# A change to a kernel

A Trainium2 kernel in raw Bass. Each change is traced through the code before it is run; then its result is given, and at the end why.

## The inputs

From the reference program:

~~~python
D_MODEL = 1024
BATCH = 1
SEQ = 256
DEPTH = 2
GRID_W = 64
NA_HEADS = 8
NA_HEAD_DIM = 64
NA_WIDTH = NA_HEADS * NA_HEAD_DIM
NA_WIN_ROWS = 8
NA_WIN_COLS = 16
NA_COL_BLOCK = NA_WIN_COLS
NA_KEY_COL_BLOCK = 2 * NA_WIN_COLS
DIFF_HEADS = 4
DIFF_HEAD_DIM = 64
DIFF_QK_WIDTH = DIFF_HEADS * 2 * DIFF_HEAD_DIM
DIFF_V_WIDTH = DIFF_HEADS * 2 * DIFF_HEAD_DIM
MLA_HEADS = 8
MLA_NOPE_DIM = 64
MLA_ROPE_DIM = 32
MLA_V_DIM = 64
MLA_Q_RANK = 384
MLA_KV_RANK = 256
MLA_WIDTH = MLA_HEADS * MLA_V_DIM
N_BRANCH = 3
BRANCH_WIDTH = 512
D_IN = 3 * NA_WIDTH + 2 * DIFF_QK_WIDTH + DIFF_V_WIDTH + MLA_Q_RANK + MLA_KV_RANK + MLA_ROPE_DIM + N_BRANCH * D_MODEL
D_FF = -(-8 * D_MODEL // (3 * 256)) * 256
ROPE_THETA = 500000.0
DIFF_ROT_DIM = DIFF_HEAD_DIM // 4
Q_BLOCK = 128
DN_ALPHA = (2 * DEPTH) ** 0.25
DN_BETA = (8 * DEPTH) ** -0.25
LN_EPS = 1e-5
RMS_EPS = 1e-6
CHUNK = 128
N_HEADS = 8
N_KV_HEADS = 2
HEAD_DIM = 64
GQA_GROUP = N_HEADS // N_KV_HEADS
SG_HEADS = 8
CONV_W = 3
def setup_inputs(seed=0):
    out = dict(first_inputs(seed))
    for name, value in second_inputs(seed + 1).items():
        if name != "x":
            out[name + "_2"] = value
    return out
def setup_inputs(seed=0):
    import zlib
    import numpy as np
    out = dict(_drawn_inputs(seed))
    spreads = {}
    factors = {'b_gate': 8.0,
     'na_rpb': 8.0,
     'diff_subln_g': 8.0,
     'mla_q_norm_g': 8.0,
     'mla_kv_norm_g': 8.0,
     'w_mla_qb': 3.157,
     'k_norm_g_2': 2.686,
     'sg_norm_g_2': 3.865,
     'conv_b_2': 3.826}
    for name, (base, spread) in spreads.items():
        noise = np.random.default_rng([zlib.crc32(name.encode()), seed]).standard_normal(out[name].shape)
        drawn = base * np.exp(spread * noise) if base else spread * noise
        out[name] = __import__('jax').numpy.asarray(drawn.astype(out[name].dtype))
    for name, factor in factors.items():
        out[name] = (out[name] * factor).astype(out[name].dtype)
    return out
~~~

## The kernel

This version passes the check below. Parts that the changes do not touch are left out, as marked.

~~~python
from contextlib import ExitStack
from collections import defaultdict, namedtuple
from itertools import chain
import math
import concourse.bass as bass
from concourse import mybir
F32 = mybir.dt.float32
F32R = mybir.dt.float32r
BF16 = mybir.dt.bfloat16
ALU = mybir.AluOpType
ACT = mybir.ActivationFunctionType
AX = mybir.AxisListType
P = 128
S = 256
D = 1024
DEPTH = 2
RING = 3
SPLIT = 4
PIECE = 2048
FF = 2816
FC = 256
NSTEP = FF // FC
NA_W, DIFF_W = 1536, 1536
MLA_Q, MLA_KV, MLA_R = 384, 256, 32
# ... lines 25 to 30 left out
C = NA_W
WINDOWS = (0, 8, 24, 32)
SBUF = (
# ... lines 34 to 43 left out
SEMS = (
# ... lines 45 to 50 left out
    "dve_step", "act_step", "pool_step",
    "moments", "rstd",
    "normed",
    "x_sq", "x_root", "qk_sq", "qk_root", "vv_sq", "vv_root", "out_sq", "out_root",
# ... lines 55 to 68 stand in the diff
        super().__init__(int)
    def up(self, name, n=1):
        self[name] += n
        return self[name]
def ffn_names(b, L, lag):
    seq = [((b, L, "up", c), (PIECE, PIECE)) for c in range(lag)]
    for c in range(lag, NSTEP):
        seq += [((b, L, "up", c), (PIECE, PIECE)), ((b, L, "dn", c - lag), (PIECE,))]
    return seq + [((b, L, "dn", c), (PIECE,)) for c in range(NSTEP - lag, NSTEP)]
def hidden_blocks(m, c):
    if c % 3 < 2:
        return [x[:, c % 3 * 2:c % 3 * 2 + 2, :] for x in (m.aTh, m.aTl)]
    return [x[:, 0:2, :] for x in (m.bTh, m.bTl)]
# ... lines 82 to 89 stand in the diff
        seq += [((1, L, "q", j), (3 * 384,)) for j in range(2)]
        seq += [((1, L, "kv", j), (2 * 512,)) for j in range(2)]
        seq += [((1, L, "b", 0, j), (PIECE,)) for j in range(2)]
        seq += [((1, L, "g", 1, j), (PIECE, PIECE)) for j in range(2)]
        seq += [((1, L, "b", 1, j), (PIECE,)) for j in range(2)]
        seq += [((1, L, "g", 2, j), (PIECE, PIECE)) for j in range(2)]
# ... lines 96 to 98 left out
    for L in range(DEPTH):
# ... lines 100 to 103 left out
def by_columns(ap):
    return ap.rearrange("p (r w c) -> p w r c", r=4, w=4)
def columns(ap):
    return ap.rearrange("p (w r c) -> p w r c", r=4, w=4)
def spread(ap, shape, axis=1):
    return ap.unsqueeze(axis).broadcast_to(shape)
def build(nc, t, out):
    first, after, call, size = {}, {}, {}, []
    for name, pieces in gemm_names():
        first[name], after[name], call[name] = len(size), len(size) + len(pieces), len(call) + 1
        size += pieces
    with ExitStack() as ctx:
        sb = [ctx.enter_context(nc.sbuf_tensor(name, shape, dt)) for name, shape, dt in SBUF]
        ps = ctx.enter_context(nc.psum_tensor("ps", [P, 8, 512], F32))
# ... lines 118 to 123 stand in the diff
        k = Kernel(nc, t, out, m, s, (s.raw0, s.raw1, s.raw2), (s.free0, s.free1, s.free2), size, first, after, call,
                   {}, [], {})
        tensor_program(k)
        sync_program(k)
# ... lines 128 to 130 left out
def sync_program(k):
    SP, t, m, s = k.nc.sync, k.t, k.m, k.s
    n = Count()
    def load_piece(src, kts, width, src2=None):
        i = n["piece"]
        slot = i % RING
        dst = m.raw[:, slot, 0:kts * width].rearrange("p (k w) -> p k w", k=kts)
        if src2 is not None:
            parts = [(dst[:, :, 0:width // 2], src), (dst[:, :, width // 2:width], src2)]
        elif kts > 1:
            h = (kts + 1) // 2
            parts = [(dst[:, 0:h], src[:, 0:h]), (dst[:, h:kts], src[:, h:kts])]
        else:
            h = width // 2
            parts = [(dst[:, :, 0:h], src[:, :, 0:h]), (dst[:, :, h:width], src[:, :, h:width])]
        if i >= RING:
            SP.wait_ge(s.w_lo, i - RING + 1)
        for d, a in parts:
            SP.dma_start(d, a).then_inc(k.raws[slot], 16)
        n.up("piece")
# ... lines 151 to 172 left out
    def out_of_psum(name):
        for th in range(2):
            bank, nth = k.bank[name, th]
            SP.wait_ge(k.free[bank], nth)
# ... lines 177 to 179 left out
    for L in range(DEPTH):
        w1 = t["w_in"][L].rearrange("(k p) n -> p k n", p=P)
        def load_cols(c0, width):
            for kt in (0, 4):
                load_piece(w1[:, kt:kt + 4, c0:c0 + width], 4, width)
        def load_gates(i):
            for j in range(2):
                load_cols(PROJ + i * D + j * 512, 512)
# ... lines 188 to 198 stand in the diff
        for w, k0 in enumerate(WINDOWS):
            for r in range(4):
                p0 = r % 2 * 64 + k0
                SP.dma_start(m.rpb[32 * r:32 * r + 32, 2 * w:2 * w + 2, :, P:S],
                             m.proj[p0:p0 + 32, r // 2, 1024:1536].rearrange("p (a b e) -> p a b e", a=2, b=2)).then_inc(s.windows_in, 16)
        load_cols(MLA_COL + MLA_Q, MLA_KV + MLA_R)
# ... lines 205 to 213 left out
        SP.dma_start(m.vec[:, 0:D], t["b_gate"][L:L + 1, 2 * D:3 * D].broadcast_to([P, D])).then_inc(s.gate_b2, 16)
# ... lines 215 to 223 left out
        SP.dma_start(m.vec[:, 0:D], t["ln1_g"][L:L + 1, :].broadcast_to([P, D])).then_inc(s.ln_in, 16)
        SP.dma_start(m.vec[:, D:2 * D], t["ln1_b"][L:L + 1, :].broadcast_to([P, D])).then_inc(s.ln_in, 16)
# ... lines 226 to 230 left out
        SP.dma_start(m.vec[:, 0:D], t["ln_g"][L + 1:L + 2, :].broadcast_to([P, D])).then_inc(s.vec, 16)
        SP.dma_start(m.vec[:, D:2 * D], t["ln_b"][L + 1:L + 2, :].broadcast_to([P, D])).then_inc(s.vec, 16)
    for L in range(DEPTH):
        w2 = t["w_in_2"][L].rearrange("(k p) n -> p k n", p=P)
        for c0 in (0, 512, VV2, U2):
# ... lines 236 to 247 left out
    for th in range(2):
# ... lines 249 to 251 left out
def pool_program(k):
    PO, t, m, s = k.nc.gpsimd, k.t, k.m, k.s
    n = Count()
    def rsqrt(sem, dst, hv, mul, eps, out=None):
        PO.wait_ge(sem, n.up(sem.name))
        PO.tensor_scalar(dst, dst, mul, eps, ALU.mult, ALU.add).then_inc(s.pool_step, 1)
        PO.wait_ge(s.pool_step, n.up("step"))
        PO.tensor_tensor(dst, dst, hv, ALU.pow).then_inc(out or s.rstd, 1)
    def rsqrt_moment(th):
        PO.wait_ge(s.moments, n.up("moments"))
        dst = m.small[:, th:th + 1]
        PO.tensor_scalar(dst, m.mv[:, th, 1:2], 1.0, LN_EPS, ALU.mult, ALU.add).then_inc(s.pool_step, 1)
        PO.wait_ge(s.pool_step, n.up("step"))
        PO.tensor_tensor(dst, dst, m.half[:, 0:1], ALU.pow).then_inc(s.rstd, 1)
    def rows(o, w):
        return m.small[:, o:o + w], m.half[:, 0:w]
    PO.wait_ge(s.init, 1)
    for th in range(2):
# ... lines 270 to 272 left out
    def rope_tables(L):
# ... lines 274 to 276 left out
        else:
            PO.dma_start(m.cw, t["conv"][0]).then_inc(s.conv_w, 16)
        for i in range(2):
            gain = m.brow[:, i * 64:i * 64 + 64].rearrange("p (a z d) -> p a z d", a=2, z=2)
            for j in range(2):
                for th in range(2):
                    angle = m.rope[:, th, 48 + 32 * j:80 + 32 * j].rearrange("p (a d) -> p a d", a=2)
                    c0 = D + 768 + i * 128 + j * 64
# ... lines 285 to 288 left out
    for L in range(DEPTH):
        PO.dma_start(m.pcol[:, 0:6], t["pcol1"][L]).then_inc(s.lay, 16)
        PO.dma_start(m.lamc[:], t["lamc"][L:L + 1, :].broadcast_to([P, 2])).then_inc(s.lay, 16)
        PO.dma_start(m.gate[:, 0, 0:256], t["lam"][L:L + 1, :].broadcast_to([P, 256])).then_inc(s.lay, 16)
        PO.wait_ge(s.lay, 64 * (L + 1))
        PO.wait_ge(s.normed, 8 * L + 4)
        PO.dma_start(m.vec[:], t["b_gate"][L:L + 1, 0:2 * D].broadcast_to([P, 2 * D])).then_inc(s.gate_b, 16)
# ... lines 296 to 298 left out
        if L + 1 < DEPTH:
            PO.wait_ge(s.negm, 24 * L + 8)
# ... lines 301 to 308 left out
    for L in range(DEPTH):
# ... lines 310 to 318 left out
        for th in range(2):
            rsqrt(s.x_sq, *rows(28 + th, 1), 1.0 / D, RMS_EPS, out=s.x_root)
        if L + 1 < DEPTH:
            PO.wait_ge(s.conv_sum, 2 * NSTEP * (L + 1))
            PO.dma_start(m.cw, t["conv"][L + 1]).then_inc(s.conv_w, 16)
def tensor_program(k):
    PE, m, s = k.nc.tensor, k.m, k.s
    ps = m.ps
    n = Count()
    def gemm(name, kts, outs, width, stat, first=True, last=True, toff=0, ths=(0, 1), parts=None, before=None):
# ... lines 329 to 334 left out
        for th in ths:
            kt = 0
            for i, c in enumerate(kts):
# ... lines 338 to 343 left out
                for j in range(c):
# ... lines 345 to 352 left out
                    for b, o in enumerate(outs(th)):
                        mm = PE.matmul(o, al, hi[:, j, b], start=False, stop=last and j == c - 1 and i == len(kts) - 1)
                    kt += 1
                    if th == 0 and i == len(kts) - 1 and j == c - 1:
                        mm.then_inc(s.th0_sum, 1)
# ... lines 358 to 364 stand in the diff
                slot, j, end = (i0 + kt // 4) % SPLIT, kt % 4, kt == 7
                before(pair, kt)
# ... lines 367 to 373 stand in the diff
                        PE.matmul(ps[:, b, 0:S], lo, m.xTh[:, kt], start=False, stop=False)
                        mm = PE.matmul(ps[:, b, 0:S], hi, m.xTl[:, kt], start=False, stop=end)
                        continue
                    if not end:
                        PE.matmul(ps[:, b, :], hi, m.xT[:, kt], start=kt == 0, stop=False)
                    mm = PE.matmul(ps[:, b, 0:S], lo, m.xTh[:, kt], start=False, stop=False)
                    if end:
                        mm = PE.matmul(ps[:, b, :], hi, m.xT[:, kt], start=False, stop=True)
                if pair == 0 and end:
                    mm.then_inc(s.th0_sum, 1)
                if pair == 1 and j == 3:
                    mm.then_inc(s.w_used, 1)
                    n.up("pieces")
# ... lines 387 to 390 left out
    xT, aT, bT = (m.xTh, m.xTl), (m.aTh, m.aTl), (m.bTh, m.bTl)
# ... lines 392 to 397 left out
        for kt in range(4):
# ... lines 399 to 401 left out
    def turn_x(th, n4, ready=None):
        if ready:
            bank, nth = k.bank[ready, th]
            PE.wait_ge(k.free[bank], nth)
# ... lines 406 to 408 left out
    def x_ready(th, kt):
        if kt in (0, 4):
# ... lines 411 to 419 left out
    def half(name, th, kts, width, stat, toff=0, before=None):
        i0, b = k.first[name], next_bank(name, th)
        o, kt = ps[:, b, 0:width], 0
        for i, count in enumerate(kts):
            hi, lo = [x[:, (i0 + i) % SPLIT, 0:count * width].rearrange("p (k w) -> p k w", k=count)
                      for x in (m.whi, m.wlo)]
            if th == 0:
                PE.wait_ge(s.w_lo, i0 + i + 1)
            for j in range(count):
                if before:
                    before(th, kt)
                ah, al = [x[:, toff + kt, th * P:(th + 1) * P] for x in stat]
                end = j == count - 1 and i == len(kts) - 1
                PE.matmul(o, ah, hi[:, j, :], start=kt == 0, stop=False)
                PE.matmul(o, ah, lo[:, j, :], start=False, stop=False)
                mm = PE.matmul(o, al, hi[:, j, :], start=False, stop=end)
                kt += 1
                if th == 0 and end:
                    mm.then_inc(s.th0_sum, 1)
                if th == 1 and j == count - 1:
                    mm.then_inc(s.w_used, 1)
                    n.up("pieces")
                if end:
                    k.halves.append((name, th))
                yield width
    def chunk(name, kts, width, stat, toff=0, before=None):
        return chain(*[half(name, th, kts, width, stat, toff, before) for th in range(2)])
    def mark(point):
        k.seen[point] = (n["pieces"], len(k.halves))
    def out_of_psum(name):
        for th in range(2):
            bank, nth = k.bank[name, th]
            PE.wait_ge(k.free[bank], nth)
    def filler(stage, steps, share):
        def fill(*point, rest=False):
            taken = 0
            while rest or taken < share:
                width = next(steps, None)
                if width is None:
                    break
                taken += width
            mark(stage + point)
        return fill
    def turn_pair(g0, g, q, kk):
        if g0 + g:
            PE.wait_ge(s.qk_out, g0 + g)
        for j, c in enumerate((q, kk)):
            for th in range(2):
                mm = PE.transpose(ps[:, 6, j * S + th * P:j * S + (th + 1) * P], m.proj[:, th, c:c + P], m.ident[:])
        mm.then_inc(s.qk_turned, 1)
    def score_pair(g0, h0, g):
        PE.wait_ge(s.qk_out, g0 + g + 1)
        if h0 + g:
            PE.wait_ge(s.exped, h0 + 2 * g)
        for th in range(2):
            for j in range(2):
                qk = m.qk[64 * j:64 * j + 64, g % 2, :]
                mm = PE.matmul(ps[:, 3 + j, th * S:(th + 1) * S], qk[:, th * P:(th + 1) * P], qk[:, S:2 * S], start=True,
# ... lines 478 to 494 stand in the diff
        PE.wait_ge(s.probs_in, p0 + i + 1)
        if p0 + i:
            PE.wait_ge(s.probs_out, p0 + i)
        for half in range(2):
            mm = PE.transpose(ps[:, 5, half * P:(half + 1) * P], m.prob[:, buf, half, 0:P], m.ident[:])
# ... lines 500 to 516 left out
        for kt in range(2):
# ... lines 518 to 524 left out
        for kt in range(2):
# ... lines 526 to 530 left out
    used, banks = [0, 0, 0], []
# ... lines 532 to 538 left out
    def bank_free(b):
        PE.wait_ge(k.free[b], used[b])
    def next_bank(name, th):
        b = banks.pop(0) if banks else n.up("halves") % 3
        if used[b]:
            PE.wait_ge(k.free[b], used[b])
# ... lines 545 to 549 left out
        for _ in range(count):
            PE.transpose(ps[:, 0, 0:P], m.ident[:], m.ident[:])
    identity_products(9)
    for L in range(DEPTH):
        def cols(*name):
            return chunk((1, L, *name), (4, 4), 512, xT)
        def branch(i, j, stat, before=None):
            return chunk((1, L, "b", i, j), (4,), 512, stat, before=before)
        if not L:
            for n4, count in ((0, 4), (1, 18)):
                turn_x(0, n4)
                identity_products(count)
        def x_ready_turn(th, kt):
            x_ready(th, kt)
# ... lines 564 to 589 stand in the diff
            fill(g, 2)
            if g:
                turn_windows(p0, 2 * g - 1, (2 * g - 1) % 4)
            fill(g, 3)
# ... lines 594 to 597 left out
        fill(5, 0, rest=True)
        g0, h0 = n.up("groups", 4) - 4, n.up("heads", 8) - 8
# ... lines 600 to 602 left out
        for i, width in enumerate(cols("g", 0, 0)):
            if i in (4, 9, 15):
                mark((1, L, "df", "pre", i))
            if i == 4:
                PE.wait_ge(s.latent_out, 2 * L + 2)
                PE.wait_ge(s.exped, h0)
# ... lines 609 to 616 left out
        def pairs_ready(m0):
            def ready(th, kt):
# ... lines 619 to 621 left out
        steps = [cols("g", 0, 1)]
# ... lines 623 to 625 left out
        fill = filler((1, L, "df"), chain(*steps), 1500)
        fill(0, 0)
        for g in range(5):
# ... lines 629 to 641 left out
            if g:
                PE.wait_ge(s.probs_out, p0 + g)
                PE.wait_ge(s.pair_out, m_na + 4)
                if y0 + g - 1:
                    PE.wait_ge(s.heads_out, y0 + g - 1)
# ... lines 647 to 652 left out
        fill(5, 0, rest=True)
        g0, h0 = n.up("groups", 8) - 8, n.up("heads", 8) - 8
        p0, m0 = n.up("probs", 8) - 8, n.up("pairs", 4) - 4
        def turn_latent(h):
            PE.wait_ge(s.qk_out, g0 + h)
# ... lines 658 to 660 left out
            mm.then_inc(s.qk_turned, 1)
        PE.wait_ge(s.rotated, 2 * L + 2)
        turn_latent(0)
        for i, width in enumerate(cols("g", 1, 0)):
# ... lines 665 to 668 left out
            if i == 11:
                PE.wait_ge(s.subln, L + 1)
                PE.wait_ge(s.exped, h0)
# ... lines 672 to 677 left out
        steps = [cols("g", 1, 1)] + [branch(1, j, bT, diff_ready) for j in range(2)] + [cols("g", 2, j) for j in range(2)]
        fill = filler((1, L, "ml"), chain(*steps), 1500)
# ... lines 680 to 703 left out
        fill(5, 0, rest=True)
        ready = pairs_ready(m0)
# ... lines 706 to 709 left out
        for width in branch(2, 0, aT, half_done):
# ... lines 711 to 721 left out
        for width in branch(2, 1, aT, half_way):
# ... lines 723 to 738 left out
        for i, (j, th, before) in enumerate(((0, 0, merged_ready), (1, 0, None), (0, 1, merged_ready), (1, 1, w_turn))):
# ... lines 740 to 750 left out
        def up(c, ths=(0, 1), parts=None, before=None):
            gemm((1, L, "up", c), (4, 4), wide((0, 1), 2 * FC), 2 * FC, xT, ths=ths, parts=parts, before=before)
        def down(c, ths=(0, 1), before=None):
            gemm((1, L, "dn", c), (2,), narrow, 512, hidden_blocks(m, c), first=c == 0, last=c == NSTEP - 1, ths=ths,
                 before=before)
# ... lines 756 to 767 left out
        up(0, before=up_turn)
# ... lines 769 to 773 left out
        for c in range(2, NSTEP):
            def ready(pair, kt):
                if c == 2 and not pair:
                    if kt == 0:
                        bank_free(2)
                    if kt == 5:
# ... lines 780 to 786 stand in the diff
                    PE.wait_ge(s.h_lo, n["h_lo"] + 1)
                down(c - 2)
        for c in range(NSTEP - 3, NSTEP):
            h_ready()
            down(c, (0,))
        down(NSTEP - 3, (1,))
        down(NSTEP - 2, (1,))
        down(NSTEP - 1, (1,), last_x_turn)
    for L in range(DEPTH):
        def x_ready_turn(th, kt):
# ... lines 797 to 799 left out
        for i, (name, kts, width, th, before) in enumerate((("q", (4, 4), 512, 0, x_ready), ("k", (8,), 256, 0, x_ready_turn),
                                                            ("q", (4, 4), 512, 1, x_ready), ("k", (8,), 256, 1, None))):
# ... lines 802 to 805 left out
        g0, h0 = n.up("groups", 4) - 4, n.up("heads", 8) - 8
        p0, m0 = n.up("probs", 8) - 8, n.up("pairs", 4) - 4
        def turn_queries(g):
            PE.wait_ge(s.qk_out, g0 + g)
# ... lines 810 to 812 left out
        for i, _ in enumerate(chunk((2, L, "vv"), (4, 4), 512, xT)):
# ... lines 814 to 817 left out
        for th in range(2):
            mm = PE.transpose(ps[:, 6, S + th * P:S + (th + 1) * P], m.proj[:, th, 512:640], m.ident[:])
        mm.then_inc(s.qk_turned, 1)
# ... lines 821 to 829 left out
        def sg_turn(gh):
            b = next_bank((2, L, "t", gh), 0)
            bank, nth = k.bank[(2, L, "m", gh), 0]
            PE.wait_ge(k.free[bank], nth)
# ... lines 834 to 840 left out
        def sg_ready(th, kt):
            if th == 0 and kt in (0, 2):
                bank, nth = k.bank[(2, L, "t", kt // 2), 0]
                PE.wait_ge(k.free[bank], nth)
        fill = filler((2, L, "at"), chain(chunk((2, L, "u"), (4, 4), 512, xT), sg_mix(0), sg_mix(1), sg_turn(0), sg_turn(1),
# ... lines 846 to 852 left out
        def turn_weights(i):
            PE.wait_ge(s.exped, h0 + i + 1)
# ... lines 855 to 862 left out
        for g in range(5):
# ... lines 864 to 868 left out
            if g < 4:
                PE.wait_ge(s.qk_out, g0 + g + 1)
                PE.wait_ge(s.exped, h0 + 2 * g)
                for th in range(2):
                    for j in range(2):
                        rows = slice(64 * j, 64 * j + 64)
                        mm = PE.matmul(ps[:, 3 + j, th * S:(th + 1) * S], m.qk[rows, g % 2, th * P:(th + 1) * P],
                                       m.qk[rows, 0, S:2 * S], start=True, stop=True)
                        if th:
                            mm.then_inc(s.scored, 1)
            if g < 3:
                turn_queries(g + 1).then_inc(s.qk_turned, 1)
            if g == 3:
                PE.wait_ge(s.pair_out, m0 + 2)
                PE.wait_ge(s.qk_out, g0 + 4)
# ... lines 884 to 901 left out
        fill(5, 1, rest=True)
# ... lines 903 to 909 left out
        for i, (j, th, before) in enumerate(((0, 0, outputs_ready), (1, 0, None), (0, 1, out_turn), (1, 1, None))):
# ... lines 911 to 928 left out
        def up(c, before=None):
            gemm((2, L, "up", c), (4, 4), wide((0, 1), 2 * FC), 2 * FC, xT, before=before)
        def up_features(c):
            def ready(pair, kt):
                if kt == 0 and c == 1 and pair:
                    PE.wait_ge(s.conv_up, 2 * NSTEP * L + 2)
                elif kt == 0 and c == 1:
                    bank_free(2)
                elif kt == 0:
# ... lines 938 to 944 stand in the diff
            gemm((2, L, "dn", c), (2,), narrow, 512, aT, first=c == 0, last=c == NSTEP - 1, toff=c % 2 * 2, ths=(th,),
                 before=before)
        def up_turn(th, kt):
# ... lines 948 to 957 left out
        up(0, before=up_turn)
# ... lines 959 to 966 left out
def scalar_program(k):
    AC, t, m, s = k.nc.scalar, k.t, k.m, k.s
    ps = m.ps
    n = Count()
    def split_to(pieces):
        while n["split"] < min(pieces, len(k.size)):
            i = n.up("split") - 1
            slot, w = i % RING, k.size[i]
            AC.wait_ge(k.raws[slot], 32 * (i // RING + 1))
            if i >= SPLIT:
                AC.wait_ge(s.w_used, i - SPLIT + 1)
            AC.activation(m.whi[:, i % SPLIT, 0:w], m.raw[:, slot, 0:w], ACT.Copy).then_inc(s.w_hi, 1)
    def split(times=1):
        split_to(n["split"] + times)
    def turn_hi_quarter(th, n4, scale=1.0):
        AC.wait_ge(s.turned, n.up("turned"))
        AC.activation(m.xTh[:, 4 * n4:4 * n4 + 4, th * P:(th + 1) * P],
                      ps[:, 4 + 2 * th + n4, :].rearrange("p (k s) -> p k s", k=4), ACT.Copy,
                      scale=scale).then_inc(s.turn_hi, 1)
# ... lines 986 to 988 left out
    def turn_hi_gains(th, n4, col):
        AC.wait_ge(s.turned, n.up("turned"))
        for kt in range(4):
            a = AC.activation(m.xTh[:, 4 * n4 + kt, th * P:(th + 1) * P], ps[:, 4 + 2 * th + n4, kt * P:(kt + 1) * P], ACT.Copy,
                              scale=m.pcol[:, col + 4 * n4 + kt:col + 4 * n4 + kt + 1])
        a.then_inc(s.turn_hi, 1)
    def wait_sum(name, th):
        if th:
            AC.wait_ge(s.w_used, k.after[name])
        else:
            AC.wait_ge(s.th0_sum, k.call[name])
    def evict(name, th):
        L, kind = name[1:3]
        bank, nth = k.bank[name, th]
        o, free = ps[:, bank, :], k.free[bank]
        root = m.small[:, th:th + 1]
        if kind in ("q", "k") and name[0] == 2:
# ... lines 1006 to 1013 left out
            AC.activation(dst, src, ACT.Square, scale=root).then_inc(free, 1)
            return
        if kind == "vv":
            v = m.proj[:, th, VV2:VV2 + 512]
            wait_sum(name, th)
            AC.activation(v, o, ACT.Gelu_apprx_tanh, scale=root).then_inc(free, 1)
            AC.wait_ge(free, nth)
            AC.activation(m.gate[:, th, 640:1152], v, ACT.Square).then_inc(s.vv_squared, 1)
        if kind == "u" and th:
            for half in range(2):
                bank, nth = k.bank[name, half]
                wait_sum(name, half)
                AC.activation(m.proj[:, half, U2:U2 + 512], ps[:, bank, :], ACT.Gelu_apprx_tanh,
                              scale=m.small[:, half:half + 1]).then_inc(k.free[bank], 1)
        if kind == "t":
            AC.wait_ge(s.turned, n.up("turned"))
            for i in range(2):
                kt = 2 * name[3] + i
                AC.activation(m.bTh[:, kt, :], o[:, i * S:(i + 1) * S], ACT.Copy,
                              scale=m.pcol[:, 4 + kt:5 + kt]).then_inc(s.turn_hi, 1)
# ... lines 1034 to 1041 stand in the diff
            q = AC.activation(m.gate[:, th, 512:512 + rank], o[:, 0:rank], ACT.Square, accum_out=m.small[:, col + th:col + th + 1])
            if th:
                q.then_inc(s.moments, 1)
            AC.activation(m.proj[:, th, c0:c0 + width], o[:, 0:width], ACT.Copy).then_inc(free, 1)
        if kind == "g":
            g = m.gate[:, th, (name[3] > 0) * D + name[4] * 512:(name[3] > 0) * D + name[4] * 512 + 512]
            AC.wait_ge(free, nth)
            AC.activation(g, g, ACT.Tanh, scale=0.5).then_inc(s.gate_tanh, 1)
        if kind == "q":
            wait_sum(name, th)
            AC.activation(m.proj[:, th, name[3] * 384:name[3] * 384 + 384], o[:, 0:384], ACT.Copy).then_inc(free, 1)
        if kind == "kv":
            c0 = 768 + name[3] * 384
            wait_sum(name, th)
            AC.activation(m.proj[:, th, c0:c0 + 384].rearrange("p (h e) -> p h e", e=96)[:, :, 0:64],
                          o.rearrange("p (h e) -> p h e", e=P)[:, :, 0:64], ACT.Copy).then_inc(s.k_out, 1)
    def catch(*point, ahead=SPLIT):
        pieces, halves = k.seen[point]
        ended = k.halves[n["halves"]:halves]
        n["halves"] = halves
        for name, th in ended:
            if name[2] != "g":
                evict(name, th)
        split_to(pieces + ahead)
        for name, th in ended:
            if name[2] == "g":
                evict(name, th)
    def exp_pair(h0, p_free, g, scale, biased=False):
        for h in (2 * g, 2 * g + 1):
            AC.wait_ge(s.negm, h0 + h + 1)
# ... lines 1072 to 1078 left out
            e.then_inc(s.exped, 1)
    def probs_out(p0, i, m_free, width=2 * S):
# ... lines 1081 to 1083 left out
        AC.activation(m.probT[:, i % 2, 0:width], ps[:, 5, 0:width], ACT.Copy).then_inc(s.probs_out, 1)
    def pair_hi(m0, g):
        AC.wait_ge(s.pairs_mixed, m0 + g + 1)
        AC.activation(m.aTh[:, g, :], ps[:, 7, (g % 2) * S:(g % 2 + 1) * S], ACT.Copy).then_inc(s.pair_hi, 1)
    def windows_hi(m0, g):
        AC.wait_ge(s.pairs_mixed, m0 + g + 1)
        AC.activation(by_columns(m.aTh[:, g, :]), columns(ps[:, 7, (g % 2) * S:(g % 2 + 1) * S]), ACT.Copy).then_inc(s.pair_hi, 1)
    def outputs_hi(kts, bank):
        AC.wait_ge(s.o_turned, n.up("o_turned"))
        for i, kt in enumerate(kts):
            a = AC.activation(m.aTh[:, kt, :], ps[:, bank, i * S:(i + 1) * S], ACT.Copy, scale=m.pcol[:, kt:kt + 1])
        a.then_inc(s.o_hi, 1)
    def blocks_hi(dst, nkt, bank0, koff=0, gain=None):
        for b in range((nkt + 1) // 2):
# ... lines 1098 to 1100 left out
            if gain is None:
                AC.activation(dst[:, koff + 2 * b:koff + 2 * b + len(kts), :], bank[:, 0:len(kts), :],
                              ACT.Copy).then_inc(s.turn_hi, 1)
            else:
                for kt in kts:
                    AC.activation(dst[:, koff + kt, :], bank[:, kt % 2, :], ACT.Copy, scale=gain(kt)).then_inc(s.turn_hi, 1)
    def out_squares(col, c0):
        for th in range(2):
# ... lines 1109 to 1111 left out
    def x_squares(th, col):
        AC.activation(m.gate[:, th, 0:D], m.x[:, th, :], ACT.Square, accum_out=m.small[:, col + th:col + th + 1]).then_inc(s.x_sq, 1)
    AC.dma_start(m.vec[:, 0:D], t["ln_g"][0:1, :].broadcast_to([P, D])).then_inc(s.vec, 16)
    AC.dma_start(m.vec[:, D:2 * D], t["ln_b"][0:1, :].broadcast_to([P, D])).then_inc(s.vec, 16)
    AC.wait_ge(s.init, 1)
    AC.activation(m.small[:, 60:61], m.half[:, 0:1], ACT.Exp)
    for L in range(DEPTH):
        if not L:
            split_to(1)
            turn_hi(0)
# ... lines 1122 to 1130 stand in the diff
            if g < 4:
                exp_pair(h0, p0 + 2 * g - 2, g, 1.0, biased=True)
            catch(1, L, "na", g, 1, ahead=0 if g else SPLIT)
            if g == 0:
# ... lines 1135 to 1150 left out
        h0, p0 = n.up("heads", 8) - 8, n.up("probs", 4) - 4
        catch(1, L, "df", 0, 0)
        for g in range(5):
# ... lines 1154 to 1161 left out
            if g:
# ... lines 1163 to 1170 left out
                y.then_inc(s.heads_out, 1)
# ... lines 1172 to 1176 left out
        h0, p0, m0 = n.up("heads", 8) - 8, n.up("probs", 8) - 8, n.up("pairs", 4) - 4
# ... lines 1178 to 1209 left out
        def up_in(c):
            AC.wait_ge(s.w_used, k.after[1, L, "up", c])
# ... lines 1212 to 1269 left out
    for L in range(DEPTH):
# ... lines 1271 to 1283 left out
        for i, ahead in ((4, SPLIT), (9, 0), (15, 0)):
            catch(2, L, "pre", i, ahead=ahead)
        h0, p0, m0 = n.up("heads", 8) - 8, n.up("probs", 8) - 8, n.up("pairs", 4) - 4
# ... lines 1287 to 1335 left out
        for th in range(2):
# ... lines 1337 to 1368 left out
        up = (2, L, "up", 0)
        for th in range(2):
# ... lines 1371 to 1374 left out
        for pair in range(2):
# ... lines 1376 to 1404 left out
def vector_program(k):
    DV, m, s = k.nc.vector, k.m, k.s
    ps = m.ps
# ... lines 1408 to 1411 left out
    def split_to(pieces):
        while n["split"] < min(pieces, len(k.size)):
            i = n.up("split") - 1
            slot, w = i % RING, k.size[i]
            DV.wait_ge(s.w_hi, i + 1)
            DV.tensor_tensor(m.wlo[:, i % SPLIT, 0:w], m.raw[:, slot, 0:w], m.whi[:, i % SPLIT, 0:w].bitcast(F32),
                             ALU.subtract).then_inc(s.w_lo, 1)
# ... lines 1419 to 1425 left out
    def apply(th, n4s=(0, 1)):
# ... lines 1427 to 1435 left out
    def turn_lo_quarter(th, n4, scale=1.0):
        h = m.xTh[:, 4 * n4:4 * n4 + 4, th * P:(th + 1) * P]
        DV.wait_ge(s.turn_hi, n.up("turn_hi"))
        DV.scalar_tensor_tensor(out=m.xTl[:, 4 * n4:4 * n4 + 4, th * P:(th + 1) * P],
                                in0=ps[:, 4 + 2 * th + n4, :].rearrange("p (k s) -> p k s", k=4), scalar=scale,
                                in1=h.bitcast(F32), op0=ALU.mult, op1=ALU.subtract).then_inc(s.turn_lo, 1)
# ... lines 1442 to 1446 left out
        for kt in range(4 * n4, 4 * n4 + 4):
# ... lines 1448 to 1452 left out
    def wait_sum(name, th):
        if th:
            DV.wait_ge(s.w_used, k.after[name])
        else:
            DV.wait_ge(s.th0_sum, k.call[name])
    def out_of_psum(name):
        for th in range(2):
            bank, nth = k.bank[name, th]
            DV.wait_ge(k.free[bank], nth)
    def evict(name, th):
        L, kind = name[1:3]
        bank, nth = k.bank[name, th]
        o, free = ps[:, bank, :], k.free[bank]
# ... lines 1466 to 1474 left out
        if kind == "t":
# ... lines 1476 to 1480 left out
            a.then_inc(free, 1)
        if kind in ("s", "a"):
# ... lines 1483 to 1485 left out
            if kind == "a":
                bank, nth = k.bank[(2, L, "s", name[3]), th]
                DV.wait_ge(k.free[bank], nth)
            DV.scalar_tensor_tensor(out=x, in0=o, scalar=m.small[:, col:col + 1], in1=x, op0=ALU.mult, op1=ALU.add).then_inc(free, 1)
# ... lines 1490 to 1493 left out
        if kind == "g":
            i, c0 = name[3], (name[3] > 0) * D + name[4] * 512
# ... lines 1496 to 1501 left out
            DV.tensor_tensor(m.gate[:, th, c0:c0 + 512], o, m.vec[:, v0:v0 + 512], ALU.add).then_inc(free, 1)
        if kind == "kv":
            c0 = 1536 + name[3] * 256
            DV.wait_ge(s.k_out, n.up("k_out"))
            DV.tensor_copy(m.proj[:, th, c0:c0 + 256].rearrange("p (h e) -> p h e", e=64),
                           o.rearrange("p (h e) -> p h e", e=P)[:, :, 64:128]).then_inc(free, 1)
        if kind == "b":
# ... lines 1509 to 1512 left out
            DV.scalar_tensor_tensor(out=g, in0=g, scalar=1.0, in1=o, op0=ALU.add, op1=ALU.mult).then_inc(free, 1)
            if i:
                both = m.gate[:, th, j * 512:j * 512 + 512]
                DV.wait_ge(free, nth)
                add = DV.tensor_tensor(both, both, g, ALU.add)
                if i == 2:
                    add.then_inc(s.merged, 1)
        if kind == "w":
            x = m.x[:, th, name[3] * 512:name[3] * 512 + 512]
            wait_sum(name, th)
            DV.scalar_tensor_tensor(out=x, in0=x, scalar=ALPHA, in1=o, op0=ALU.mult, op1=ALU.add).then_inc(free, 1)
            DV.wait_ge(free, nth)
            stats(th, name[3])
    def catch(*point, ahead=SPLIT):
        pieces, halves = k.seen[point]
        for name, th in k.halves[n["halves"]:halves]:
            evict(name, th)
        n["halves"] = halves
        split_to(pieces + ahead)
    def rotate_diff(L):
        rows = m.proj[:, :, C:C + 1024].rearrange("p t (h d) -> p t h d", d=64)
# ... lines 1534 to 1546 left out
    def rotate_latent(L, part):
# ... lines 1548 to 1557 left out
        else:
            tk = [m.gate[:, :, D + 768 + i * 16:D + 784 + i * 16] for i in range(2)]
            then(rotate(kr[:, :, 0:16], kr[:, :, 16:32], cs, sn, tk[0], tk[1]))
            DV.tensor_copy(kf[:, 0, :, 64:96], spread(kr[:, 0, :], [P, 8, 32]))
            DV.tensor_copy(kf[:, 1, :, 64:96], spread(kr[:, 1, :], [P, 8, 32])).then_inc(s.rotated, 1)
# ... lines 1563 to 1572 stand in the diff
            then(DV.tensor_reduce(m.negm[:, h % 4, 0, :], ps[:, 3 + h % 2, :].rearrange("p (t s) -> p t s", t=2), AX.X, ALU.max))
            DV.tensor_scalar(m.negm[:, h % 4, 1, :], m.negm[:, h % 4, 0, :], -scale, None, ALU.mult).then_inc(s.negm, 1)
    def biased_maxima(h0, p0, g):
        for h in (2 * g, 2 * g + 1):
            DV.wait_ge(s.scored, h0 + h + 1)
# ... lines 1578 to 1583 left out
            DV.tensor_scalar(m.negm[:, h % 4, 1, :], m.negm[:, h % 4, 0, :], -1.0, None, ALU.mult).then_inc(s.negm, 1)
    def normalise_pair(h0, g, width=S):
        DV.wait_ge(s.exped, h0 + 2 * g + 2)
# ... lines 1587 to 1592 left out
    def subtract_pair(h0, g):
        DV.wait_ge(s.exped, h0 + 2 * g + 2)
        then(DV.reciprocal(m.ri[:, 2 * g:2 * g + 2, :], m.rs[:, 2 * g:2 * g + 2, :]))
        then(DV.scalar_tensor_tensor(out=m.ri[:, 2 * g + 1, :], in0=m.ri[:, 2 * g + 1, :], scalar=m.small[:, 8:9],
                                     in1=m.rs[:, 2 * g, :], op0=ALU.mult, op1=ALU.mult))
        p1, p2 = m.prob[:, 2 * g % 4], m.prob[:, (2 * g + 1) % 4]
        for th in range(2):
# ... lines 1600 to 1606 left out
    def windows_lo(g):
        DV.wait_ge(s.pair_hi, n.up("pair_hi"))
        DV.tensor_tensor(by_columns(m.aTl[:, g, :]), columns(ps[:, 7, (g % 2) * S:(g % 2 + 1) * S]),
                         by_columns(m.aTh[:, g, :].bitcast(F32)), ALU.subtract).then_inc(s.pair_out, 1)
# ... lines 1611 to 1634 left out
        for i, kt in enumerate(kts):
            a = DV.scalar_tensor_tensor(out=m.aTl[:, kt, :], in0=ps[:, bank, i * S:(i + 1) * S], scalar=m.pcol[:, kt:kt + 1],
                                        in1=m.aTh[:, kt, :].bitcast(F32), op0=ALU.mult, op1=ALU.subtract)
        a.then_inc(s.o_lo, 1)
    DV.memset(m.half[:], -0.5).then_inc(s.init, 1)
    DV.wait_ge(s.x_in, 16)
# ... lines 1641 to 1647 stand in the diff
            split_to(n0 + 1)
            turn_lo(0)
            split_to(n0 + 2)
            DV.wait_ge(s.x_in2, 16)
# ... lines 1652 to 1658 left out
            catch(1, L, "n", i)
        lv = m.gate[:, 0, 0:256].rearrange("p (a b d) -> p a b d", a=2, b=2)
        lp = m.gate[:, 1, 0:128].rearrange("p (a d) -> p a d", a=2)
        DV.wait_ge(s.lay, 64 * (L + 1))
# ... lines 1663 to 1679 stand in the diff
            if g == 1:
                DV.wait_ge(s.lam_exp, L + 1)
                then(DV.scalar_tensor_tensor(out=m.small[:, 8:9], in0=m.small[:, 6:7], scalar=-1.0, in1=m.small[:, 7:8],
                                             op0=ALU.mult, op1=ALU.add))
# ... lines 1684 to 1690 left out
        h0 = n.up("heads", 8) - 8
# ... lines 1692 to 1714 left out
        h0 = n.up("heads", 8) - 8
# ... lines 1716 to 1722 left out
        DV.wait_ge(s.heads_out, 4 * L + 4)
# ... lines 1724 to 1843 left out
    for L in range(DEPTH):
# ... lines 1845 to 1872 left out
        for th in range(2):
            rotate_rows(th, 512, 2, 1)
        for th in range(2):
# ... lines 1876 to 1882 left out
        h0, m0 = n.up("heads", 8) - 8, 8 * DEPTH + 4 * L
# ... lines 1884 to 1887 left out
        def queries_out(g):
# ... lines 1889 to 1891 left out
        def heads_out(g):
# ... lines 1893 to 1985 left out
        for pair in range(2):
# ... lines 1987 to 2003 left out
        for th in range(2):
# ... lines 2005 to 2031 left out
def rpb_rows(rpb):
# ... lines 2033 to 2042 left out
    keys = np.array(WINDOWS)[window][:, :, None] + np.arange(P) % 32
    a = a[:, :, (np.arange(P) % 64 // 16)[None, :, None], column[:, :, None], np.arange(P) // 32, keys]
    return a.transpose(0, 3, 1, 2, 4)
def lay_out(i):
    import numpy as np
    def cols(a):
        return a.reshape(DEPTH, -1, P).transpose(0, 2, 1)
# ... lines 2050 to 2063 left out
    cw = np.concatenate([i["conv_w_2"], i["conv_b_2"][:, None]], 1)
    cw = cw.reshape(DEPTH, 4, 2, NSTEP, 2, P)
# ... lines 2066 to 2079 left out
~~~

## The check

Each version is built for the chip and then run in the instruction-level simulator with its race detector on. The run must end, and the outputs must be finite and agree with the reference within bounds. A version can fail by a data race, a semaphore race, a deadlock, NaN or inf, wrong values, a read of memory that it has not written, or a refusal by the build. The simulator fills memory that was never written with NaN and refuses most reads of bytes that still belong to an earlier tile.

## Change 1, to the kernel above

~~~diff
--- before.py
+++ after.py
@@ -55,14 +55,14 @@
     "turned", "turn_hi", "turn_lo",
     "gate_tanh", "merged",
     "windows_in", "rotated", "subln", "lam", "lam_exp",
-    "qk_turned", "qk_out", "scored", "negm", "exped", "heads_out",
+    "features_low", "queries_out", "keys_out", "qk_turned", "qk_out", "scored", "negm", "exped", "heads_out",
     "probs_in", "probs_turned", "probs_out", "heads_mixed", "pairs_mixed", "pair_hi", "pair_out",
     "latent_out", "k_out",
     "up_in", "up_low", "up_read", "up_silu", "up_out", "hidden", "h_turned", "h_hi", "h_lo", "x_sum",
     "tables", "vv_squared", "sg_in", "sg_mixed", "o_turned", "o_hi", "o_lo", "conv_w", "conv_up", "conv_in", "conv_sum", "conv_silu", "conv_out", "conv_low", "conv_read", "conv_root",
 )
 Sems = namedtuple("Sems", SEMS)
-Tensors = namedtuple("Tensors", [n for n, _, _ in SBUF] + ["ps", "down", "cw", "sgw", "brow", "xTh", "xTl"])
+Tensors = namedtuple("Tensors", [n for n, _, _ in SBUF] + ["ps", "down", "query", "key", "low", "cw", "sgw", "brow", "xTh", "xTl"])
 Kernel = namedtuple("Kernel", "nc t out m s raws free size first after call bank halves seen")
 class Count(defaultdict):
     def __init__(self):
@@ -82,8 +82,7 @@
 def gemm_names():
     seq = []
     for L in range(DEPTH):
-        seq += [((1, L, "n", j), (PIECE, PIECE)) for j in range(3)]
-        seq += [((1, L, "d", j), (PIECE, PIECE)) for j in range(2)]
+        seq += [((1, L, *name), (PIECE, PIECE)) for name in (("n", 2), ("d", 0), ("n", 0), ("n", 1), ("d", 1))]
         seq += [((1, L, "lq"), (4 * MLA_Q,) * 2), ((1, L, "lkv"), (4 * (MLA_KV + MLA_R),) * 2)]
         seq += [((1, L, "d", 2), (PIECE, PIECE))]
         seq += [((1, L, "g", 0, j), (PIECE, PIECE)) for j in range(2)]
@@ -118,6 +117,8 @@
         named = dict(zip([n for n, _, _ in SBUF], sb))
         flat = named["rpb"][:].rearrange("p a b c -> p (a b c)")
         m = Tensors(*sb, ps, ps[:, 4:8, :].rearrange("p (t n) w -> p t (n w)", t=2),
+                    *[named["proj"][:, i, 0:4 * S].rearrange("p (g s) -> p g s", g=4) for i in range(2)],
+                    named["gate"][:, :, D:2 * D].rearrange("p i (g s) -> p i g s", g=4),
                     flat[:, 0:NSTEP * 16].rearrange("p (c f k) -> p c f k", c=NSTEP, f=4),
                     flat[:, D:2 * D].rearrange("p (h q) -> p h q", h=8), flat[:, 2 * D:2 * D + 640], named["xT"][:, :, 0, :], named["xT"][:, :, 1, :])
         s = Sems(*[ctx.enter_context(nc.semaphore(name)) for name in SEMS])
@@ -188,11 +189,11 @@
         def load_branch(i):
             for j in range(2):
                 load_block(t["w_branch"][L, i], (0, 4), j * 512, 512)
-        load_piece(w1[:, 0:4, 0:512], 4, 512)
+        load_piece(w1[:, 0:4, 1024:1536], 4, 512)
         if not L:
             SP.dma_start(m.x[:, 1, :], t["x"][0, P:S, :]).then_inc(s.x_in2, 16)
-        load_piece(w1[:, 4:8, 0:512], 4, 512)
-        for j in range(1, 5):
+        load_piece(w1[:, 4:8, 1024:1536], 4, 512)
+        for j in (3, 0, 1, 4):
             load_cols(j * 512, 512)
         load_cols(MLA_COL, MLA_Q)
         out_of_psum((1, L, "n", 2))
@@ -358,7 +359,7 @@
                     if th == 1 and j == c - 1:
                         mm.then_inc(s.w_used, 1)
                         n.up("pieces")
-    def by_features(name, before, first, joined=True):
+    def by_features(name, before, banks, joined=True):
         i0 = k.first[name]
         for pair in range(2):
             for kt in range(8):
@@ -367,7 +368,7 @@
                 if pair == 0 and j == 0:
                     PE.wait_ge(s.w_lo, i0 + kt // 4 + 1)
                 for f in (2 * pair, 2 * pair + 1):
-                    o, b = j * 2 * FC + f * P, f ^ first
+                    o, b = j * 2 * FC + f * P, banks[f]
                     hi, lo = [x[:, slot, o:o + P] for x in (m.whi, m.wlo)]
                     if not joined:
                         PE.matmul(ps[:, b, 0:S], hi, m.xTh[:, kt], start=kt == 0, stop=False)
@@ -478,17 +479,17 @@
                                stop=True)
                 if th:
                     mm.then_inc(s.scored, 1)
-    def score_windows(g0, h0, g):
-        PE.wait_ge(s.qk_out, g0 + g + 1)
+    def score_windows(h0, g, count):
+        PE.wait_ge(s.keys_out, count)
         if h0 + g:
             PE.wait_ge(s.exped, h0 + 2 * g)
         for w, k0 in enumerate(WINDOWS):
             half, b = w // 2, w % 2
             for j in range(2):
-                qk = m.qk[64 * j:64 * j + 64, g % 2, :]
-                keys = qk[:, S:2 * S].rearrange("p (r c) -> p r c", r=4)[:, :, k0:k0 + 32]
-                mm = PE.matmul(ps[64 * b:64 * b + 64, 3 + j, half * P:(half + 1) * P], qk[:, w * 64:w * 64 + 64], keys,
-                               start=True, stop=True)
+                rows = slice(64 * j, 64 * j + 64)
+                keys = m.key[rows, g, :].rearrange("p (r c) -> p r c", r=4)[:, :, k0:k0 + 32]
+                mm = PE.matmul(ps[64 * b:64 * b + 64, 3 + j, half * P:(half + 1) * P], m.query[rows, g, w * 64:w * 64 + 64],
+                               keys, start=True, stop=True)
                 if w == 3:
                     mm.then_inc(s.scored, 1)
     def turn_windows(p0, i, buf):
@@ -564,26 +565,25 @@
             if kt == 7:
                 for n4 in range(2):
                     turn_x(1, n4)
-        for i, (j, th, before) in enumerate(((0, 0, x_ready), (1, 0, x_ready_turn), (0, 1, x_ready), (1, 1, None))):
-            for width in half((1, L, "n", j), th, (4, 4), 512, xT, before=before):
+        for i, (name, th, before) in enumerate(((("n", 2), 0, x_ready), (("d", 0), 0, x_ready_turn), (("n", 2), 1, x_ready),
+                                                (("d", 0), 1, None))):
+            for width in half((1, L, *name), th, (4, 4), 512, xT, before=before):
                 pass
             mark((1, L, "n", i))
-        g0, h0 = n.up("groups", 4) - 4, n.up("heads", 8) - 8
+        def banks_read(pair, kt):
+            if kt == 0:
+                PE.wait_ge(s.queries_out, 2 * L + pair + 1)
+        by_features((1, L, "n", 0), lambda pair, kt: None, (3, 4, 5, 6))
+        by_features((1, L, "n", 1), banks_read, (3, 4, 5, 6))
+        h0 = n.up("heads", 8) - 8
         p0, m0 = n.up("probs", 8) - 8, n.up("pairs", 4) - 4
-        steps = chain(cols("n", 2), cols("d", 0), cols("d", 1), chunk((1, L, "lq"), (4, 4), MLA_Q, xT),
+        steps = chain(cols("d", 1), chunk((1, L, "lq"), (4, 4), MLA_Q, xT),
                       chunk((1, L, "lkv"), (4, 4), MLA_KV + MLA_R, xT), cols("d", 2))
-        fill = filler((1, L, "na"), steps, 2200)
-        for _ in range(2):
-            next(steps)
-        out_of_psum((1, L, "n", 0))
-        out_of_psum((1, L, "n", 1))
-        turn_pair(g0, 0, 0, 512)
+        fill = filler((1, L, "na"), steps, 1500)
         fill(0, 0)
         for g in range(5):
             if g < 4:
-                score_windows(g0, h0, g)
-            if g < 3:
-                turn_pair(g0, g + 1, P * (g + 1), 512 + P * (g + 1))
+                score_windows(h0, g, 2 * L + g // 2 + 1)
             fill(g, 1)
             if g:
                 turn_windows(p0, 2 * g - 2, (2 * g - 2) % 4)
@@ -780,7 +780,7 @@
                         h_turn(5)
                 elif c > 2 and kt == 0:
                     PE.wait_ge(s.up_read, reads + 2 * (c - 3) + pair + 1)
-            by_features((1, L, "up", c), ready, 2)
+            by_features((1, L, "up", c), ready, (2, 3, 0, 1))
             if c < end:
                 h_ready()
                 if c == 2:
@@ -938,7 +938,7 @@
                     PE.wait_ge(s.conv_read, 2 * (NSTEP - 2) * L + 2 * (c - 2) + pair + 1)
                 if c == 1 and pair == 0 and kt in (4, 6):
                     (conv_turn, root_turn)[kt // 2 - 2]()
-            by_features((2, L, "up", c), ready, 2, joined=c < NSTEP - 1)
+            by_features((2, L, "up", c), ready, (2, 3, 0, 1), joined=c < NSTEP - 1)
         def down(c, th, before=None):
             if not th:
                 PE.wait_ge(s.h_lo, n.up("h_lo"))
@@ -1034,8 +1034,7 @@
         if kind in ("n", "d"):
             c0 = name[3] * 512 + (C if kind == "d" else 0)
             wait_sum(name, th)
-            scale = 0.125 if name[2:] == ("n", 0) else 1.0
-            AC.activation(m.proj[:, th, c0:c0 + 512], o, ACT.Copy, scale=scale).then_inc(free, 1)
+            AC.activation(m.proj[:, th, c0:c0 + 512], o, ACT.Copy).then_inc(free, 1)
         if kind in ("lq", "lkv"):
             c0, width, rank, col = (MLA_COL, MLA_Q, MLA_Q, 24) if kind == "lq" else (MLA_COL + MLA_Q, MLA_KV + MLA_R, MLA_KV, 26)
             wait_sum(name, th)
@@ -1122,9 +1121,14 @@
             split_to(4)
         catch(1, L, "n", 0)
         turn_hi(1)
-        for i in (1, 2):
+        for i in (1, 2, 3):
             catch(1, L, "n", i)
-        catch(1, L, "n", 3, ahead=SPLIT - 2)
+        for i in range(2):
+            for pair in range(2):
+                wait_sum((1, L, "n", i), pair)
+                AC.activation(m.low[:, i, 2 * pair:2 * pair + 2, :], ps[:, 3 + 2 * pair:5 + 2 * pair, S:2 * S], ACT.Copy,
+                              scale=(1.0, 0.125)[i]).then_inc(s.features_low, 1)
+            split_to(k.after[1, L, "n", i] + SPLIT - i)
         h0, p0, m0 = n.up("heads", 8) - 8, n.up("probs", 8) - 8, n.up("pairs", 4) - 4
         catch(1, L, "na", 0, 0, ahead=SPLIT - 1)
         for g in range(5):
@@ -1563,10 +1567,18 @@
     def qk_out(rows, buf):
         DV.wait_ge(s.qk_turned, n.up("groups"))
         DV.tensor_copy(m.qk[0:rows, buf, :], ps[0:rows, 6, :]).then_inc(s.qk_out, 1)
-    def qk_by_columns(buf):
-        DV.wait_ge(s.qk_turned, n.up("groups"))
-        DV.tensor_copy(columns(m.qk[:, buf, 0:S]), by_columns(ps[:, 6, 0:S]))
-        DV.tensor_copy(m.qk[:, buf, S:2 * S], ps[:, 6, S:2 * S]).then_inc(s.qk_out, 1)
+    def query_pair(L, pair):
+        wait_sum((1, L, "n", 0), pair)
+        DV.wait_ge(s.features_low, 4 * L + pair + 1)
+        for g in (2 * pair, 2 * pair + 1):
+            a = DV.tensor_tensor(columns(m.query[:, g, :]), by_columns(ps[:, 3 + g, 0:S]), by_columns(m.low[:, 0, g, :]), ALU.add)
+        a.then_inc(s.queries_out, 1)
+    def key_pair(L, pair):
+        wait_sum((1, L, "n", 1), pair)
+        DV.wait_ge(s.features_low, 4 * L + pair + 3)
+        gs = slice(2 * pair, 2 * pair + 2)
+        DV.scalar_tensor_tensor(out=m.key[:, gs, :], in0=ps[:, 3 + 2 * pair:5 + 2 * pair, 0:S], scalar=0.125, in1=m.low[:, 1, gs, :],
+                                op0=ALU.mult, op1=ALU.add).then_inc(s.keys_out, 1)
     def maxima(h0, g, scale):
         for h in (2 * g, 2 * g + 1):
             DV.wait_ge(s.scored, h0 + h + 1)
@@ -1641,7 +1653,7 @@
     for n4 in range(2):
         stats(0, n4)
     for L in range(DEPTH):
-        n0 = k.first[1, L, "n", 0]
+        n0 = k.first[1, L, "n", 2]
         if not L:
             DV.wait_ge(s.vec, 32)
             apply(0)
@@ -1663,17 +1675,20 @@
         then(DV.tensor_tensor(lp, lv[:, :, 0, :], lv[:, :, 1, :], ALU.mult))
         DV.tensor_reduce(m.small[:, 4:6], lp, AX.X, ALU.add).then_inc(s.lam, 1)
         catch(1, L, "n", 2)
-        catch(1, L, "n", 3, ahead=SPLIT - 2)
+        catch(1, L, "n", 3)
+        for pair in range(2):
+            query_pair(L, pair)
+        split_to(k.after[1, L, "n", 0] + SPLIT)
+        for pair in range(2):
+            key_pair(L, pair)
+        split_to(k.after[1, L, "n", 1] + SPLIT - 1)
         h0, p0 = n.up("heads", 8) - 8, n.up("probs", 8) - 8
-        qk_by_columns(0)
         catch(1, L, "na", 0, 0, ahead=SPLIT - 1)
         for g in range(5):
             if g in (1, 2, 3):
                 normalise_pair(h0, g - 1, P)
             if g < 4:
                 biased_maxima(h0, p0, g)
-            if g < 3:
-                qk_by_columns((g + 1) % 2)
             catch(1, L, "na", g, 1, ahead=0 if g else SPLIT)
             if g == 3:
                 normalise_pair(h0, g, P)
~~~

### Trace

1. Hunks in order.
 - Semaphores `features_low`, `queries_out`, `keys_out` are added. So are views `query` = proj[:,0,0:1024], `key` = proj[:,1,0:1024], `low` = gate[:,:,D:2D].
 - `gemm_names` becomes n2, d0, n0, n1, d1, lq, lkv, d2, and the SP loads are reordered.
 - `by_features` takes a bank tuple; the two FFN callers pass (2,3,0,1).
 - `score_windows` reads `key`/`query` and waits `keys_out`.
 - PE runs halves for n2 and d0, then two `by_features` on banks 3-6. The window `turn_pair` calls go, and the filler share becomes 1500.
 - ACT loses the q scale and gains four copies into `low`.
 - DVE gains `query_pair`/`key_pair`, loses `qk_by_columns`, and `n0` is taken from "n", 2.

2. Load order against names. SP loads columns 1024 (n2), then j = 3, 0, 1, 4: 1536 (d0), 0 (n0), 512 (n1), 2048 (d1), then lq. In layer 0 these are pieces 0-1, 2-3, 4-5, 6-7, 8-9, 10-11, matching `gemm_names` and the PE issue order. `th0_sum` arrives as n2=1, d0=2, n0=3, n1=4, matching `k.call`. The old `f ^ 2` gave 2,3,0,1, the same as the new tuple.

3. Splitter counts. The marks "n" 0..3 hold pieces 0, 0, 2, 4, so the catches split to 4, 4, 6, 8. Split index 7 waits `w_used` 4, which d0's second half supplies. PE's n0 needs `w_lo` 5 and 6, and n1 needs 7 and 8; both are given before ACT or DVE waits on n0. ACT then does `split_to(6+4)`, whose index 9 waits `w_used` 6, already met by the pair-1 wait. After n1 it does 8+3=11, whose last wait is `w_used` 7. DVE splits to 10 and 11 behind `w_hi`. SP's piece 10 needs `w_lo` 8. No cycle appears. The next catch, at 8+3, adds nothing, and PE's first filler needs only piece 8.

4. Do the smaller filler steps starve PE? At 1500 a 512-wide step takes three yields. After (0,0) PE is in piece 8; after (0,1) it is in piece 9, and the catch there with ahead 4 reaches 12. d1 ends at yield 16 and lq needs pieces 10 and 11, both covered. Piece 12 is first wanted near (2,3). Later catches stand partly in omitted lines, so that far end cannot be counted. The splits in each default ACT catch at mark p wait on `w_used` only up to p, which PE has already passed by that mark.

5. Do the new products overwrite live PSUM? `turn_x` uses banks 4,5 for th 0 and 6,7 for th 1. The halves with `x_ready` run for both th before `by_features`; the waits inside `x_ready` are partly left out. The same gate has to protect xTh/xTl before a half's products, so both splits of x, and therefore the reads of those banks, precede it. Bank 3 in layer 1 was last an FFN "up" bank; its contents led to the hidden blocks and the x that PE now multiplies. `identity_products` uses bank 0.

6. Bank handover between n0 and n1. ACT reads columns S:2S of banks 3,4 after `th0_sum` 3 and increments `features_low` to 4L+1. DVE waits `4 * L + pair + 1`, so ACT and DVE do not read the same bank together. PE's n1 waits `2 * L + pair + 1` on `queries_out` before kt 0 of each pair. Each `query_pair` issues two adds with the increment on the second; the Trainium skill calls the DVE queue strict FIFO, with the next op held by the drain, so the second's completion covers the first's read. Keys wait 4L+3 and 4L+4, the third and fourth ACT increments. This closes.

7. Does bank 5 close? At g=0 and g=1 PE waits only `keys_out` 2L+1, yet `turn_windows` writes bank 5 at g=1 while `key_pair(1)` reads banks 5,6. The path: the transpose waits `probs_in`, which rests on exps that wait `negm`. `negm` is incremented by `biased_maxima`, which DVE issues after `key_pair(1)`; its `then` results and PSUM reads complete behind it in FIFO order. ACT's read of bank 5 precedes that through `features_low`. Ordered.

8. Bank 6 and the removed groups. PE and DVE both lose four "groups" per layer; `qk_turned` and `qk_out` lose the same four. The first diff `turn_pair` has g0=0 in layer 0 and skips the `qk_out` wait, but PE had passed `keys_out` 2L+2 at g=2. In layer 1 g0 is 12, equal to 4+8 real increments. Score banks 3,4 at g=0 are held by `keys_out` 2L+1.

9. Arithmetic. Joined products put hi·xTh plus lo·xTh in 0:S, and hi·xTl in S:2S. Query adds the two unscaled; key computes 0.125·main + 0.125·low. Formerly q carried 0.125; the product is the same, and a power of two rounds exactly. Feature block f is the pair of heads g=f, with 64 rows each. Query is stored window-first through `columns`/`by_columns`; keys stay in token order and are sliced by k0. Both match the removed transposed layout.

10. Operand legality. The query add has one PSUM input and the pattern `windows_lo` already uses. The key op has one PSUM input and [P,2,256] patterns. Matmul operands come from 64-row slices starting at 0 or 64, and outputs start at 64·b. The dtype of proj stands in an omitted line; it already feeds PE transposes, and both score operands come from it.

11. Is `low` shared with another writer? lam uses gate[:,0,0:256] and gate[:,1,0:128]; lq/lkv squares stay below D (512 to 896). `rotate_latent` writes D+512 up on DVE, after DVE's own reads of `low`. Gate products for branches 1 and 2 are also later on DVE. Pool's table code is partly left out; its `brow` gain lives in the rpb storage, so it belongs after the window phase.

12. Is `query`/`key` overwritten early? MLA "q" evictions write proj 0:768 on ACT in a later stage, after ACT has run all four window exps, which follow all scores through `negm`. V at 1024:1536 is disjoint; SP still waits for n2 to leave PSUM before its window DMA. In layer 1 the DVE writes follow PE products that depend on the whole previous layer.

13. Removed PE `out_of_psum` on n0 and n1: no printed line still looks up `k.bank` for those names. The remaining halves take banks 0-2 through `next_bank` with its own wait. Four fewer halves per layer rotate the assignments; the counts are dynamic.

14. Forecast: no printed line leads to a failure. The riskiest new access is the bank 5 transpose against `key_pair(1)`, closed by `probs_in` resting on `negm` issued after that read. Residual risk lies in omitted catches and in hidden uses of gate's upper half.

Verdict before the run: it passes the check (chance of passing: 77 in 100).

### Result

The version passed the check. It also gave the right result on a Trainium2 chip.

## Why change 1 passed

A near version deadlocked:

~~~text
DeadlockException: Deadlock detected!
simulate(): machine quiescent with 48 timeline(s) still parked — deadlock:
  core 0 I-11594: parked on SemWait { wait: SyncWait { sync_type: semaphore, id: 103, ant_name: Some("w_hi"), wait_mode: sem_ge_imm, wait_value: Some(5), wait_reg: None }, receive_overhead_ns: 7 }
[cut]
~~~

From that version to this one:

~~~diff
--- before.py
+++ after.py
@@ -1654,5 +1654,5 @@
         stats(0, n4)
     for L in range(DEPTH):
-        n0 = k.first[1, L, "n", 0]
+        n0 = k.first[1, L, "n", 2]
         if not L:
             DV.wait_ge(s.vec, 32)
~~~

One place that is easy to break is the start of layer 0 on DVE. The change moves `("n", 0)` from first to third place in `gemm_names`, so its first piece goes from 0 to 4. DVE splits `n0 + 1` pieces before `turn_lo(0)`, so `n0` must be low enough that ACT can split those pieces before any product of x has ended; the first piece of the product issued first is. `n0 = k.first[1, L, "n", 2]` keeps it at 0: DVE splits one piece, then supplies the low half of x.

The near version keeps `k.first[1, L, "n", 0]`, which is now 4. `split_to(5)` reaches index 4 and waits `w_hi` for 5, the value in the message. ACT does only `split_to(4)` before `catch(1, L, "n", 0)`, and that catch waits `th0_sum` for the first half of n2. The products of n2 use `xTl`, which DVE writes in the `turn_lo(0)` it has not reached. ACT's own index 4 also waits `w_used` 1. The circle is DVE, ACT, PE, DVE.

The message names the semaphore and value, not the engine; DVE is likely, since the printed waits on `w_hi` are DVE's. The rule comes from the code: a split ahead of x may not need a piece whose buffer is freed by products of x. Before the change, `("n", 0)` was itself first, which protected the old line.

The trace in hindsight. The pass was reached without a test of the line the near version breaks: step 1 lists "`n0` is taken from "n", 2" and no later step runs `split_to(n0 + 1)`. Step 3 decided the splitter counts from the "n" catches on, and those recount correctly.

Step 6 is false in "with the next op held by the drain". The vector page says a next op that is not held starts earlier, and the second query add has the first's start quadrants, so its model does not hold it. FIFO order remains as the ground, and the run passed.

Steps 4, 5, 10 and 11 rested partly on left-out lines. The pass settles, for the simulator, their doubts about later catches, `x_ready`, proj's dtype and the upper half of gate; the chip run gave the right result.

To carry over. When a change reorders a list of streamed weight pieces, recompute every index looked up by a product's name, and run the splits before the first product against the buffer depth and against what that product still needs from the same engine.
